# A change to a kernel

A Trainium2 kernel in Tile. Each change is traced through the code before it is run; then its result is given, and at the end why.

## The inputs

From the reference program:

~~~python
D_MODEL = 2048
BATCH = 1
SEQ = 256
DEPTH = 2
HEAD_DIM = 128
ROPE_THETA = 10000.0
GRID_W = 64
BLOCK = 128
EPS = 1e-6
NEG_INF = -1e30
A_HEADS = 4
A_KV = 2
A_WINDOW = 128
B_HEADS = 4
B_KV = 4
B_PATTERNS = ((128, 1), (512, 4), (2048, 16))
C_HEADS = 4
C_KV = 2
D_HEADS = 4
D_KV = 4
NA_ROWS = 8
NA_COLS = 16
MIXER_HEADS = ((A_HEADS, A_KV), (B_HEADS, B_KV), (C_HEADS, C_KV), (D_HEADS, D_KV))
N_BRANCH = 4
BRANCH_W = A_HEADS * HEAD_DIM
IN_COLS = sum((2 * h + 2 * kv) * HEAD_DIM for h, kv in MIXER_HEADS)
kernel_name = "hybrid_gated_parallel_mixers_encoder"
_drawn_inputs = setup_inputs
def setup_inputs(seed: int = 0) -> dict:
    key = jax.random.key(seed)
    ks = jax.random.split(key, 14)
    nrm = jax.random.normal
    f32 = jnp.float32
    return {
        "x": nrm(ks[0], (BATCH, SEQ, D_MODEL), f32),
        "c": nrm(ks[1], (BATCH, D_MODEL), f32),
        "norm_g": 1.0 + 0.02 * nrm(ks[2], (DEPTH, D_MODEL), f32),
        "w_ada": nrm(ks[3], (DEPTH, D_MODEL, 3 * D_MODEL), f32) * D_MODEL ** -0.5,
        "b_ada": 0.01 * nrm(ks[4], (DEPTH, 3 * D_MODEL), f32),
        "w_in": nrm(ks[5], (DEPTH, D_MODEL, IN_COLS), f32) * D_MODEL ** -0.5,
        "a_sink": nrm(ks[6], (DEPTH, A_HEADS), f32),
        "c_q_norm": 1.0 + 0.02 * nrm(ks[7], (DEPTH, HEAD_DIM), f32),
        "c_k_norm": 1.0 + 0.02 * nrm(ks[8], (DEPTH, HEAD_DIM), f32),
        "d_rel_bias": 0.1 * nrm(ks[9], (DEPTH, D_HEADS, 2 * NA_ROWS - 1, 2 * NA_COLS - 1), f32),
        "w_gate_merge": nrm(ks[10], (DEPTH, D_MODEL, N_BRANCH * D_MODEL), f32) * D_MODEL ** -0.5,
        "w_branch": nrm(ks[11], (DEPTH, N_BRANCH, BRANCH_W, D_MODEL), f32) * BRANCH_W ** -0.5,
        "w_out": nrm(ks[12], (DEPTH, D_MODEL, D_MODEL), f32) * D_MODEL ** -0.5,
        "final_g": 1.0 + 0.02 * nrm(ks[13], (D_MODEL,), f32),
    }
def setup_inputs(seed=0):
    import zlib
    import numpy as np
    out = dict(_drawn_inputs(seed))
    spreads = {}
    factors = {'norm_g': 4.406,
     'b_ada': 4.149,
     'a_sink': 8.0,
     'c_q_norm': 8.0,
     'c_k_norm': 8.0,
     'd_rel_bias': 5.105,
     'final_g': 2.791}
    for name, (base, spread) in spreads.items():
        noise = np.random.default_rng([zlib.crc32(name.encode()), seed]).standard_normal(out[name].shape)
        drawn = base * np.exp(spread * noise) if base else spread * noise
        out[name] = __import__('jax').numpy.asarray(drawn.astype(out[name].dtype))
    for name, factor in factors.items():
        out[name] = (out[name] * factor).astype(out[name].dtype)
    return out
~~~

## The kernel

This version passes the check below.

~~~python
import math
from contextlib import ExitStack
import numpy as np
import concourse.bass as bass
import concourse.tile as tile
from concourse import mybir
from concourse._compat import with_exitstack
F32 = mybir.dt.float32
F32R = mybir.dt.float32r
AF = mybir.ActivationFunctionType
ALU = mybir.AluOpType
AX = mybir.AxisListType
P = 128
DM = 2048
SEQ = 256
DEPTH = 2
HD = 128
NT = SEQ // P
KT = DM // P
CH = 512
NCH = DM // CH
EPS = 1e-6
NEG = -1e30
SCALE = HD ** -0.5
GRID_W = 64
NA_ROWS, NA_COLS = 8, 16
ADA_GROUPS = ((2, 3, 3, 4, 4), (4, 4, 4, 4))
START_ORDER = (0, 1, 2, 9, 8, 7, 6, 5, 4, 3, 13, 12, 11, 10)
BRANCHES = ((4, 2, 0), (4, 4, 3), (4, 2, 7), (4, 4, 10))
@with_exitstack
def trunk_kernel(ctx: ExitStack, tc: tile.TileContext, a, out):
    nc = tc.nc
    def pool(name, bufs, **kw):
        return ctx.enter_context(tc.tile_pool(name=name, bufs=bufs, **kw))
    PSUM = bass.MemoryType.PSUM
    const = pool("const", 1)
    wraw = pool("wraw", 3)
    wsp = pool("wsp", 3)
    big = pool("big", 1)
    adap = pool("adap", 2)
    qkp = pool("qkp", 2)
    one = pool("one", 1)
    two = pool("two", 2)
    sm = pool("sm", 4)
    ps_acc = pool("ps_acc", 4, space=PSUM)
    ps_s = pool("ps_s", 1, space=PSUM)
    ps_t = pool("ps_t", 2, space=PSUM)
    def load_const(name, shape, src):
        t = const.tile(shape, F32, name=name)
        nc.scalar.dma_start(t, src)
        return t
    ident = load_const("ident", [P, P], a["ident"])
    ones = const.tile([P, P], F32, name="ones")
    nc.gpsimd.memset(ones, 1.0)
    ccol = load_const("ccol", [P, KT], a["c"])
    csil = const.tile([P, KT], F32, name="csil")
    nc.scalar.activation(csil, ccol, AF.Silu)
    cb = const.tile([P, DM], F32, name="cb")
    crow = one.tile([1, DM], F32, name="gate")
    nc.sync.dma_start(crow, a["c_row"])
    for q in range(NCH):
        ps = ps_t.tile([P, 4, P], F32, name="T").rearrange("p a b -> p (a b)")
        nc.tensor.matmul(ps, ones[0:1, :], crow[:, q * CH:(q + 1) * CH], start=True, stop=True)
        nc.scalar.activation(cb[:, q * CH:(q + 1) * CH], ps, AF.Silu)
    def late_consts():
        return (load_const("rope1", [P, 2, NT, HD // 2], a["rope1"]),
                load_const("mask_a", [P, SEQ + P], a["mask_a"]), load_const("mask_b", [P, SEQ + P], a["mask_b"]))
    rope1 = mask_a = mask_b = None
    xscr = nc.dram_tensor("x_scratch", [NT, P, DM], F32, kind="Internal").ap()
    hold = []
    def load_w(src):
        raw = wraw.tile([P, 4, CH], F32, name="wr")
        tc.keep_in_program_order(nc.sync.dma_start(raw, src))
        if hold:
            hold[1] -= 1
            if hold[1] < 1:
                hold.clear()
        parts = []
        for h in range(2):
            hi = wsp.tile([P, 2, CH], F32R, name="wh", bufs=4)
            lo = wsp.tile([P, 2, CH], F32R, name="wl", bufs=4)
            r = raw[:, 2 * h:2 * h + 2, :]
            nc.scalar.copy(hi, r)
            if hold and (h or hold[1] < 2):
                with tc.issue_after(hold[0]):
                    nc.vector.tensor_sub(lo, r, hi.bitcast(F32))
            else:
                nc.vector.tensor_sub(lo, r, hi.bitcast(F32))
            parts += [(hi[:, 0, :], lo[:, 0, :]), (hi[:, 1, :], lo[:, 1, :])]
        return parts
    def split_to(dst_h, dst_l, src):
        nc.scalar.copy(dst_h, src)
        return nc.vector.tensor_sub(dst_l, src, dst_h.bitcast(F32))
    def mm3(ps, xh, xl, w, start, stop):
        wh, wl = w
        nc.tensor.matmul(ps, xh, wh, start=start, stop=False)
        nc.tensor.matmul(ps, xh, wl, start=False, stop=False)
        nc.tensor.matmul(ps, xl, wh, start=False, stop=stop)
    side = []
    def advance():
        while side:
            try:
                next(side[0])
                return
            except StopIteration:
                side.pop(0)
    def finish(done):
        while not done():
            advance()
    def dense(actT, srcs, skew=False):
        ps = [ps_acc.tile([P, CH], F32, name="acc") for _ in range(NT)]
        n = 4 * len(srcs)
        body = srcs[:2] if skew else srcs
        for kg, src in enumerate(body):
            w = load_w(src)
            background()
            for j in range(4):
                k = 4 * kg + j
                for t in range(NT):
                    mm3(ps[t], actT[t][0][:, k, :], actT[t][1][:, k, :], w[j], k == 0, k == n - 1)
            advance()
        if skew:
            w = load_w(srcs[2]) + load_w(srcs[3])
            for t in range(NT):
                for k in range(8, n):
                    mm3(ps[t], actT[t][0][:, k, :], actT[t][1][:, k, :], w[k - 8], False, k == n - 1)
        return ps
    def rsqrt(dst, src, n, mul):
        v = sm.tile([P, 8], F32, name="rs_v")[:, :n]
        nc.vector.tensor_scalar(v, src, mul, EPS, op0=ALU.mult, op1=ALU.add)
        s = sm.tile([P, 8], F32, name="rs_s")[:, :n]
        nc.scalar.activation(s, v, AF.Sqrt)
        y = sm.tile([P, 8], F32, name="rs_y")[:, :n]
        nc.vector.reciprocal(y, s)
        t = sm.tile([P, 8], F32, name="rs_t")[:, :n]
        nc.vector.tensor_mul(t, y, y)
        nc.vector.tensor_mul(t, t, v)
        nc.vector.tensor_scalar(t, t, -0.5, 1.5, op0=ALU.mult, op1=ALU.add)
        nc.vector.tensor_mul(dst, y, t)
    pending = []
    credit = [0.0, 0.0]
    def background():
        credit[0] += credit[1]
        while credit[0] >= 1.0:
            credit[0] -= 1.0
            if pending:
                pending.pop(0)()
    def ada_load(src, early=False):
        if early:
            raw = two.tile([P, 2048], F32, name="yT")
        else:
            raw = wraw.tile([P, 4, CH], F32, name="wr").rearrange("p a b -> p (a b)")
        tc.keep_in_program_order(nc.sync.dma_start(raw, src))
        return raw
    def ada_norm(l, early):
        shift = one.tile([P, KT], F32, name="shift", bufs=2)
        gs = one.tile([P, KT], F32, name="gs", bufs=2)
        bcol = one.tile([P, 2, KT], F32, name="bcol", bufs=2)
        nc.scalar.dma_start(bcol, a["b_cols"][l])
        g = one.tile([P, KT], F32, name="gcol", bufs=2)
        nc.scalar.dma_start(g, a["g_cols"][l])
        groups = []
        c0 = 0
        for m in ADA_GROUPS[l]:
            steps = []
            for i in range(2 * m):
                def step(i=i, m=m, c0=c0):
                    raw = ada_load(a["w_ada_n"][l, 2 * c0 + i], early and i % 2 == 0)
                    k = c0 + i // 2
                    nc.vector.scalar_tensor_tensor(raw, raw, 1.0, cb, op0=ALU.mult, op1=ALU.mult,
                                                   accum_out=(shift if i % 2 else gs)[:, k:k + 1])
                    if i == 2 * m - 1:
                        c = slice(c0, c0 + m)
                        nc.vector.tensor_add(gs[:, c], gs[:, c], bcol[:, 1, c])
                        nc.vector.scalar_tensor_tensor(gs[:, c], gs[:, c], 1.0, g[:, c], op0=ALU.add, op1=ALU.mult)
                        nc.vector.tensor_add(shift[:, c], shift[:, c], bcol[:, 0, c])
                steps.append(step)
            groups.append((c0, m, steps))
            c0 += m
        return gs, shift, groups
    def ada_gate(l):
        box = {}
        steps = []
        for q in range(NCH):
            for kb in range(4):
                def step(q=q, kb=kb):
                    if kb == 0:
                        if q:
                            total(q - 1)
                        else:
                            box["gate"] = one.tile([P, DM], F32, name="gate")
                            nc.scalar.dma_start(box["gate"], a["b_gate"][l:l + 1, :].to_broadcast([P, DM]))
                        acc = box["acc"] = adap.tile([P, CH], F32, name="ada_acc")
                    acc = box["acc"]
                    raw = ada_load(a["w_ada_g"][l, kb, q].rearrange("p a b -> p (a b)"), False)
                    for j in range(4):
                        k = 4 * kb + j
                        r = raw[:, j * CH:(j + 1) * CH]
                        if k == 0:
                            nc.vector.tensor_scalar(acc, r, csil[:, 0:1], None, op0=ALU.mult)
                        else:
                            nc.vector.scalar_tensor_tensor(acc, r, csil[:, k:k + 1], acc, op0=ALU.mult, op1=ALU.add)
                steps.append(step)
        def total(q):
            ps = ps_t.tile([P, 4, P], F32, name="T").rearrange("p a b -> p (a b)")
            nc.tensor.matmul(ps, ones, box["acc"], start=True, stop=True)
            g = box["gate"][:, q * CH:(q + 1) * CH]
            nc.vector.tensor_add(g, ps, g)
            if q == NCH - 1:
                box["done"] = True
        steps.append(lambda: total(NCH - 1))
        return box, steps
    def act_tiles():
        return [(big.tile([P, KT, P], F32R, name=f"aT_h{t}"), big.tile([P, KT, P], F32R, name=f"aT_l{t}"))
                for t in range(NT)]
    def normed(hT, x, rstd, gs, shift, c0, m, act):
        for t in range(NT):
            xn = two.tile([P, CH], F32, name="xn", tag="t2k", bufs=4)[:, :m * P]
            src = x[t][:, c0 * P:(c0 + m) * P]
            if act:
                nc.scalar.activation(xn, src, AF.Copy, scale=rstd[t])
            else:
                nc.vector.tensor_scalar(xn, src, rstd[t], None, op0=ALU.mult)
            ps = ps_t.tile([P, 4, P], F32, name="T")
            for j in range(m):
                nc.tensor.transpose(ps[:, j, :], xn[:, j * P:(j + 1) * P], ident)
            hf = two.tile([P, 4, P], F32, name="hf", tag="t2k", bufs=4)
            for j in range(m):
                k = c0 + j
                if act or j % 2:
                    nc.scalar.activation(hf[:, j, :], ps[:, j, :], AF.Identity, scale=gs[:, k:k + 1],
                                         bias=shift[:, k:k + 1])
                else:
                    nc.vector.tensor_scalar(hf[:, j, :], ps[:, j, :], gs[:, k:k + 1], shift[:, k:k + 1],
                                            op0=ALU.mult, op1=ALU.add)
            ins = split_to(hT[t][0][:, c0:c0 + m, :], hT[t][1][:, c0:c0 + m, :], hf[:, :m, :]).ins
            if not act and c0 == 0 and t == 0:
                hold[:] = [ins, 3]
    def rope(dst, src, t, nh):
        cos, sin = (rope1[:, i, t, None, :].to_broadcast([P, nh, HD // 2]) for i in range(2))
        t1 = two.tile([P, 4, HD], F32, name="rp1", tag="t2k", bufs=4)[:, :nh, :]
        t2 = two.tile([P, 4, HD], F32, name="rp2", tag="t2k", bufs=4)[:, :nh, :]
        lo, hi = slice(0, HD // 2), slice(HD // 2, HD)
        for d in (lo, hi):
            nc.vector.tensor_mul(t1[:, :, d], src[:, :, d], cos)
        nc.vector.tensor_mul(t2[:, :, lo], src[:, :, hi], sin)
        nc.vector.tensor_mul(t2[:, :, hi], src[:, :, lo], sin)
        nc.vector.tensor_sub(dst[:, :, lo], t1[:, :, lo], t2[:, :, lo])
        nc.vector.tensor_add(dst[:, :, hi], t1[:, :, hi], t2[:, :, hi])
    def axial_rope(dst, src, t, nh, tab):
        cos, sin = tab[:, 0, t, :], tab[:, 1, t, :]
        t1 = two.tile([P, 4, HD], F32, name="rp1", tag="t2k", bufs=4)[:, :nh, :]
        t2 = two.tile([P, 4, HD], F32, name="rp2", tag="t2k", bufs=4)[:, :nh, :]
        nc.vector.tensor_mul(t1, src, cos[:, None, :].to_broadcast([P, nh, HD]))
        e = HD // 4
        for b in range(2):
            for s in range(2):
                o = b * 2 * e
                d = slice(o + s * e, o + (s + 1) * e)
                f = slice(o + (1 - s) * e, o + (2 - s) * e)
                nc.vector.tensor_mul(t2[:, :, d], src[:, :, f], sin[:, None, d].to_broadcast([P, nh, e]))
        nc.vector.tensor_add(dst, t1, t2)
    def to_heads(dstT, src, t, nh):
        ps = ps_t.tile([P, 4, P], F32, name="T")
        for h in range(nh):
            nc.tensor.transpose(ps[:, h, :], src[:, h, :], ident)
        nc.scalar.copy(dstT[:, :, t * P:(t + 1) * P], ps[:, :nh, :])
    def head_norm(src, nh):
        ss = sm.tile([P, 8], F32, name="hn_ss")[:, :nh]
        junk = two.tile([P, CH], F32, name="hn_j", tag="t2k", bufs=4)[:, :HD]
        for h in range(nh):
            nc.scalar.activation(junk, src[:, h, :], AF.Square, accum_out=ss[:, h:h + 1])
        r = sm.tile([P, 8], F32, name="hn_r")[:, :nh]
        rsqrt(r, ss, nh, 1.0 / HD)
        return r
    def heads_state(nkv):
        return {
            "qT": qkp.tile([P, 4, SEQ], F32, name="qT"),
            "kT": qkp.tile([P, nkv, SEQ], F32, name=f"kT{nkv}", bufs=1),
            "v": qkp.tile([P, NT, nkv * HD], F32, name=f"v{nkv}", bufs=1),
            "sg": qkp.tile([P, NT, 4 * HD], F32, name="sg"),
        }
    def put_gate(st, src):
        for t in range(NT):
            nc.scalar.activation(st["sg"][:, t, :], src[t], AF.Silu)
    def put_v(st, src):
        for t in range(NT):
            w = src[t].shape[-1]
            nc.scalar.copy(st["v"][:, t, :w], src[t])
    def put_qk(n, dstT, src, nh, ctab, gi, in_sbuf):
        rots = []
        for t in range(NT):
            s = src[t].rearrange("p (h d) -> p h d", d=HD)
            if n == 3 and in_sbuf:
                rots.append(s)
                continue
            rot = two.tile([P, 4, HD], F32, name="rot", tag="t2k", bufs=4)[:, :nh, :]
            if n == 3:
                nc.scalar.copy(rot, s)
            elif n == 2:
                r = head_norm(s, nh)
                axial_rope(rot, s, t, nh, ctab[gi])
                nc.vector.tensor_mul(rot, rot, r[:, :, None].to_broadcast([P, nh, HD]))
            else:
                rope(rot, s, t, nh)
            rots.append(rot)
        def stages():
            for t in range(NT):
                to_heads(dstT[:, :nh, :], rots[t], t, nh)
            yield
        side.append(stages())
    def inproj(l, n, hT, ctab, given=None):
        nh, nkv, c0 = BRANCHES[n]
        st = given.pop("st", None) if given else None
        if st is None:
            st = heads_state(nkv)
        def chunk(c):
            if given and c in given:
                return given[c]
            return dense(hT, [a["w_in"][l - 1, kg, c0 + c] for kg in range(4)])
        put_gate(st, chunk(2 if nkv == 2 else 3))
        if nkv == 4:
            src = chunk(2)
            if src is not None:
                put_v(st, src)
        src = chunk(1)
        if nkv == 2:
            put_v(st, [s[:, 2 * HD:] for s in src])
        put_qk(n, st["kT"], [s[:, :nkv * HD] for s in src], nkv, ctab, 1, bool(given))
        put_qk(n, st["qT"], chunk(0), nh, ctab, 0, bool(given))
        return st
    def start(x, stats, ada, hT):
        gs, shift, groups = ada
        sa, sb = heads_state(2), heads_state(4)
        S = ps_s.tile([P, 2, NT, SEQ], F32, name="S").rearrange("p a t k -> p a (t k)")
        res = [[S[:, t, :] for t in range(NT)], [ps_acc.tile([P, CH], F32, name="acc") for _ in range(NT)]]
        pc = [one.tile([P, 2, NT, CH], F32, name=nm) for nm in ("gate", "dbias")]
        flat = lambda x: x.rearrange("p a b -> p (a b)").rearrange("p (a b) -> p a b", a=NT)
        part = {2: sa["sg"], 6: sb["sg"], 5: sb["v"], 4: flat(sb["kT"]), 3: flat(sb["qT"]),
                10: pc[0][:, 0], 11: pc[0][:, 1], 12: pc[1][:, 0], 13: pc[1][:, 1]}
        late = {}
        units = [0, [], []]
        anchor = [None]
        def weight():
            i = units[0]
            if i % 4 == 0 and i:
                units[1] = load_w(a["w_start"][i // 4])
            units[0] += 1
            return units[1][i % 4]
        def chunk(c, k0, m):
            w = [weight() for _ in range(m)]
            if c < 2:
                for j in range(m):
                    for t in range(NT):
                        mm3(res[c][t], hT[t][0][:, k0 + j, :], hT[t][1][:, k0 + j, :], w[j],
                            k0 + j == 0, k0 + j == KT - 1)
                return
            if c in (7, 8, 9) and not late:
                pq = two.tile([P, 2, NT, CH], F32, name="yT")
                late.update({9: pq[:, 0], 8: pq[:, 1], 7: two.tile([P, NT, CH], F32, name="pr")})
                part.update(late)
            for t in range(NT):
                ps = ps_acc.tile([P, CH], F32, name="acc")
                for j in range(m):
                    mm3(ps, hT[t][0][:, k0 + j, :], hT[t][1][:, k0 + j, :], w[j], j == 0, j == m - 1)
                dst = part[c][:, t, :]
                if k0 == 0:
                    anchor[0] = nc.scalar.copy(dst, ps).ins
                else:
                    nc.vector.tensor_add(dst, ps, dst)
        for s in groups[0][2]:
            s()
        units[1] = load_w(a["w_start"][0])
        rstd = [inv_rms(ss, inv_rms_head(ss)) for ss in stats]
        for g, (k0, m, _) in enumerate(groups):
            normed(hT, x, rstd, gs, shift, k0, m, True)
            if g + 1 == len(groups):
                break
            steps = list(groups[g + 1][2])
            n, done = len(steps), 0
            for i, c in enumerate(START_ORDER):
                while done < min(n, -(-(i + 1) * n // 12)):
                    steps[done]()
                    done += 1
                chunk(c, k0, m)
        for c in START_ORDER[:3]:
            chunk(c, k0, m)
        def rest():
            for c in START_ORDER[3:]:
                chunk(c, k0, m)
                advance()
        tiles = lambda x: [x[:, t, :] for t in range(NT)]
        A = {"st": sa, 0: res[0], 1: res[1], 2: tiles(part[2])}
        B = {"st": sb, 0: tiles(part[3]), 1: tiles(part[4]), 2: None, 3: tiles(part[6])}
        C = {i: tiles(part[7 + i]) for i in range(3)}
        D = {i: tiles(part[10 + i]) for i in range(4)}
        return A, B, C, D, rest, anchor[0]
    def attention(n, st, dbias, sink, out):
        nkv = BRANCHES[n][1]
        heads = [[(2 * hp + j, 2 * hp + j if nkv == 4 else hp) for j in range(2)] for hp in range(2)]
        prs, rds = [], []
        for hp in range(2):
            S = ps_s.tile([P, 2, NT, SEQ], F32, name="S")
            for j, (h, kv) in enumerate(heads[hp]):
                for t in range(NT):
                    nc.tensor.matmul(S[:, j, t, :], st["qT"][:, h, t * P:(t + 1) * P], st["kT"][:, kv, :],
                                     start=True, stop=True)
            mx = sm.tile([P, 2, NT], F32, name="mx")
            nm = sm.tile([P, 2, NT], F32, name="nm")
            pr = two.tile([P, 2, NT, SEQ], F32, name="pr")
            if n == 2:
                nc.vector.tensor_reduce(mx, S, axis=AX.X, op=ALU.max)
                nc.vector.tensor_scalar(nm, mx, -SCALE, None, op0=ALU.mult)
                src, sc = S, SCALE
            else:
                if n == 3:
                    nc.vector.scalar_tensor_tensor(pr.rearrange("p h t k -> p (h t k)"),
                                                   S.rearrange("p h t k -> p (h t k)"), SCALE,
                                                   dbias[:, 2 * hp:2 * hp + 2].rearrange("p h t k -> p (h t k)"),
                                                   op0=ALU.mult, op1=ALU.add)
                else:
                    m = mask_a if n == 0 else mask_b
                    for t in range(NT):
                        bias = m[:, None, (1 - t) * P:(1 - t) * P + SEQ].to_broadcast([P, 2, SEQ])
                        nc.vector.scalar_tensor_tensor(pr[:, :, t, :], S[:, :, t, :], SCALE, bias,
                                                       op0=ALU.mult, op1=ALU.add)
                nc.vector.tensor_reduce(mx, pr, axis=AX.X, op=ALU.max)
                if n == 0:
                    sk = sink[:, 2 * hp:2 * hp + 2, None].to_broadcast([P, 2, NT])
                    nc.vector.tensor_max(mx, mx, sk)
                nc.vector.tensor_scalar(nm, mx, -1.0, None, op0=ALU.mult)
                src, sc = pr, 1.0
            den = sm.tile([P, 2, NT], F32, name="den")
            for j in range(2):
                for t in range(NT):
                    nc.scalar.activation(pr[:, j, t, :], src[:, j, t, :], AF.Exp, bias=nm[:, j, t:t + 1], scale=sc,
                                         accum_out=den[:, j, t:t + 1])
            if n == 0:
                es = sm.tile([P, 2, NT], F32, name="es")
                nc.vector.tensor_add(es, sk, nm)
                nc.scalar.activation(es, es, AF.Exp)
                nc.vector.tensor_add(den, den, es)
            rd = sm.tile([P, 2, NT], F32, name="rd")
            nc.vector.reciprocal(rd, den)
            prs.append(pr)
            rds.append(rd)
            yield
        for hp in range(2):
            pTs = []
            for j in range(2):
                pp = ps_t.tile([P, 4, P], F32, name="T")
                for t in range(NT):
                    for kt in range(NT):
                        nc.tensor.transpose(pp[:, 2 * t + kt, :], prs[hp][:, j, t, kt * P:(kt + 1) * P], ident)
                pT = two.tile([P, 4, P], F32, name="pT")
                nc.scalar.copy(pT, pp)
                pTs.append(pT)
            yield
            O = ps_t.tile([P, 4, P], F32, name="T")
            for j, (h, kv) in enumerate(heads[hp]):
                for t in range(NT):
                    for kt in range(NT):
                        nc.tensor.matmul(O[:, 2 * j + t, :], pTs[j][:, 2 * t + kt, :],
                                         st["v"][:, kt, kv * HD:(kv + 1) * HD],
                                         start=kt == 0, stop=kt == NT - 1)
            for j, (h, kv) in enumerate(heads[hp]):
                for t in range(NT):
                    y = st["sg"][:, t, h * HD:(h + 1) * HD]
                    nc.vector.scalar_tensor_tensor(y, O[:, 2 * j + t, :], rds[hp][:, j, t:t + 1], y,
                                                   op0=ALU.mult, op1=ALU.mult)
            yield
        yt = two.tile([P, NT, 2, 4, P], F32R, name="yT")
        for t in range(NT):
            ps = ps_t.tile([P, 4, P], F32, name="T")
            for h in range(4):
                nc.tensor.transpose(ps[:, h, :], st["sg"][:, t, h * HD:(h + 1) * HD], ident)
            split_to(yt[:, t, 0], yt[:, t, 1], ps)
        out[n] = [(yt[:, t, 0], yt[:, t, 1]) for t in range(NT)]
        yield
    def merge(l, n, hT, yT, M):
        for q in range(NCH):
            g = dense(hT, [a["w_gate_merge"][l, kg, 4 * n + q] for kg in range(4)])
            sig = []
            for t in range(NT):
                s = M[t][:, q * CH:(q + 1) * CH] if n == 0 else two.tile([P, CH], F32, name="sig", tag="t2k", bufs=4)
                nc.scalar.activation(s, g[t], AF.Sigmoid)
                sig.append(s)
            pj = dense(yT, [a["w_branch"][l, n, q]])
            for t in range(NT):
                m = M[t][:, q * CH:(q + 1) * CH]
                if n == 0:
                    nc.vector.tensor_mul(m, pj[t], m)
                else:
                    tmp = two.tile([P, CH], F32, name="mtmp", tag="t2k", bufs=4)
                    nc.vector.tensor_mul(tmp, pj[t], sig[t])
                    nc.vector.tensor_add(m, m, tmp)
    def c_tables(l):
        tabs = []
        ropea = two.tile([P, 2, NT, HD], F32, name="ropea", tag="t2k", bufs=4)
        nc.scalar.dma_start(ropea, a["ropea"])
        gains = two.tile([P, 2, HD], F32, name="gains", tag="t2k", bufs=4)
        for gi, name in enumerate(("c_q_norm", "c_k_norm")):
            g = gains[:, gi, :]
            nc.scalar.dma_start(g, a[name][l:l + 1, :].to_broadcast([P, HD]))
            tab = one.tile([P, 2, NT, HD], F32, name=f"ctab{gi}")
            nc.gpsimd.tensor_mul(tab[:, 0], ropea[:, 0], g[:, None, :].to_broadcast([P, NT, HD]))
            for b in range(2):
                for s in range(2):
                    d = slice(64 * b + 32 * s, 64 * b + 32 * s + 32)
                    f = slice(64 * b + 32 * (1 - s), 64 * b + 32 * (1 - s) + 32)
                    nc.gpsimd.tensor_mul(tab[:, 1, :, d], ropea[:, 1, :, d],
                                         g[:, None, f].to_broadcast([P, NT, 32]))
            tabs.append(tab)
        return tabs
    x, rstd = [], []
    for t in range(NT):
        xt = big.tile([P, DM], F32, name=f"xm{t}")
        nc.sync.dma_start(xt, a["x"][t * P:(t + 1) * P, :])
        x.append(xt)
    def square(ss, xc, q):
        junk = two.tile([P, CH], F32, name="pr")
        nc.scalar.activation(junk, xc, AF.Square, accum_out=ss[:, q:q + 1])
    def inv_rms_head(ss):
        tot = sm.tile([P, 1], F32, name="sst")
        nc.vector.tensor_reduce(tot, ss[:, :NCH - 1], axis=AX.X, op=ALU.add)
        nc.vector.tensor_scalar(tot, tot, 1.0 / DM, EPS, op0=ALU.mult, op1=ALU.add)
        return tot
    def inv_rms(ss, head):
        ir = sm.tile([P, 8], F32, name="ir")
        s, v, y, t, r = (ir[:, i:i + 1] for i in range(5))
        nc.scalar.activation(s, ss[:, NCH - 1:NCH], AF.Sqrt, scale=1.0 / DM, bias=head)
        nc.vector.scalar_tensor_tensor(v, ss[:, NCH - 1:NCH], 1.0 / DM, head, op0=ALU.mult, op1=ALU.add)
        nc.vector.reciprocal(y, s)
        nc.vector.scalar_tensor_tensor(t, y, y, v, op0=ALU.mult, op1=ALU.mult)
        nc.vector.tensor_scalar(t, t, -0.5, 1.5, op0=ALU.mult, op1=ALU.add)
        nc.vector.tensor_mul(r, y, t)
        return r
    def layer_consts(l):
        sink = one.tile([P, 4], F32, name="sink", bufs=2)
        nc.scalar.dma_start(sink, a["a_sink"][l:l + 1, :].to_broadcast([P, 4]))
        return c_tables(l), sink
    def load_bias(l):
        dbias = one.tile([P, 4, NT, SEQ], F32, name="dbias")
        nc.scalar.dma_start(dbias, a["d_bias"][l])
        return dbias
    stats = []
    for t in range(NT):
        ss = sm.tile([P, 8], F32, name="ss")
        for q in range(NCH):
            square(ss, x[t][:, q * CH:(q + 1) * CH], q)
        stats.append(ss)
    ada = ada_norm(0, True)
    for l in range(DEPTH):
        hT = act_tiles()
        if l == 0:
            A, B, C, D, rest, anchor = start(x, stats, ada, hT)
            with tc.issue_after(anchor):
                rope1, mask_a, mask_b = late_consts()
                ctab, sink = layer_consts(l)
                nxt = ada_norm(1, False)
            norm_steps = [s for g in nxt[2] for s in g[2]]
            gate_box, steps = ada_gate(l)
            pending.extend(norm_steps[:24] + steps + norm_steps[24:])
            credit[1] = 0.56
        else:
            gs, shift, groups = ada
            for c0, m, _ in groups:
                normed(hT, x, rstd, gs, shift, c0, m, False)
            ctab, sink = layer_consts(l)
            gate_box, steps = ada_gate(l)
            pending.extend(steps)
            credit[:] = [-1.0, 0.2]
            A = B = C = D = None
        yT = {}
        def attend(n, st, dbias=None):
            side.append(attention(n, st, dbias, sink, yT))
        def merged(n):
            finish(lambda: n in yT)
            merge(l, n, hT, yT.pop(n), M)
        attend(0, inproj(l, 0, hT, ctab, A))
        if l == 0:
            rest()
            finish(lambda: 0 in yT)
            stc = inproj(l, 2, hT, ctab, C)
        attend(1, inproj(l, 1, hT, ctab, B))
        M = [big.tile([P, DM], F32, name=f"xm{t}") for t in range(NT)]
        merged(0)
        attend(2, stc if l == 0 else inproj(l, 2, hT, ctab))
        finish(lambda: 1 in yT)
        if l == 0:
            st = inproj(l, 3, hT, ctab, D)
            dbias = load_bias(l)
            attend(3, st, dbias)
            merged(1)
        else:
            merged(1)
            dbias = load_bias(l)
            attend(3, inproj(l, 3, hT, ctab), dbias)
        merged(2)
        merged(3)
        while "done" not in gate_box:
            pending.pop(0)()
        gate = gate_box["gate"]
        if l == 0:
            ada = nxt
        mT = act_tiles()
        for q in range(NCH):
            for t in range(NT):
                ps = ps_t.tile([P, 4, P], F32, name="T")
                for j in range(4):
                    o = (4 * q + j) * P
                    nc.tensor.transpose(ps[:, j, :], M[t][:, o:o + P], ident)
                c = slice(4 * q, 4 * q + 4)
                split_to(mT[t][0][:, c, :], mT[t][1][:, c, :], ps)
        xold = a["x"].rearrange("(t p) d -> t p d", p=P) if l == 0 else xscr
        x = [big.tile([P, DM], F32, name=f"xm{t}") for t in range(NT)]
        last = l + 1 == DEPTH
        if last:
            fg = one.tile([P, DM], F32, name="dbias")
            nc.scalar.dma_start(fg, a["final_g"].to_broadcast([P, DM]))
        ss = [sm.tile([P, 8], F32, name="ss") for _ in range(NT)]
        rstd, head = [None] * NT, [None] * NT
        for q in range(NCH):
            while q == NCH - 1 and pending:
                pending.pop(0)()
            c = slice(q * CH, (q + 1) * CH)
            xr = []
            for t in range(NT):
                r = two.tile([P, CH], F32, name="pT")
                nc.scalar.dma_start(r, xold[t, :, c])
                xr.append(r)
            ps = dense(mT, [a["w_out"][l, kg, q] for kg in range(4)], skew=q == NCH - 1)
            for t in range(NT):
                tmp = two.tile([P, CH], F32, name="mtmp", tag="t2k", bufs=4)
                nc.vector.tensor_mul(tmp, ps[t], gate[:, c])
                nc.vector.tensor_add(x[t][:, c], tmp, xr[t])
                square(ss[t], x[t][:, c], q)
                if not last:
                    nc.scalar.dma_start(xscr[t, :, c], x[t][:, c])
                if q == 0 and t == 0:
                    pre = sm.tile([P, 1], F32, name="pre")
                    nc.scalar.activation(pre, ss[0][:, 0:1], AF.Sqrt)
                if q == NCH - 2:
                    head[t] = inv_rms_head(ss[t])
                if q == NCH - 1:
                    rstd[t] = inv_rms(ss[t], head[t])
                if last:
                    nc.vector.tensor_mul(x[t][:, c], x[t][:, c], fg[:, c])
                if last and q == NCH - 1:
                    for h in range(NCH):
                        c = slice(h * CH, (h + 1) * CH)
                        nc.vector.tensor_scalar(x[t][:, c], x[t][:, c], rstd[t], None, op0=ALU.mult)
                        (nc.sync if h % 2 else nc.scalar).dma_start(out[t * P:(t + 1) * P, c], x[t][:, c])
def _rope_tables(pos, dim):
    inv = np.float32(10000.0) ** (-np.arange(0, dim, 2, dtype=np.float32) / np.float32(dim))
    ang = pos.astype(np.float32)[:, None] * inv[None, :].astype(np.float32)
    ang = np.concatenate([ang, ang], axis=-1)
    sin = np.sin(ang)
    sin[:, :dim // 2] *= -1.0
    return np.cos(ang).astype(np.float32), sin.astype(np.float32)
def _tokens(tab):
    return np.ascontiguousarray(np.swapaxes(tab.reshape(NT, P, *tab.shape[1:]), 0, 1))
def _constants():
    pos = np.arange(SEQ)
    c1, s1 = _rope_tables(pos, HD)
    cr, sr = _rope_tables(pos // GRID_W, HD // 2)
    cc, sc = _rope_tables(pos % GRID_W, HD // 2)
    ca, sa = np.concatenate([cr, cc], -1), np.concatenate([sr, sc], -1)
    d = np.abs(np.arange(P)[:, None] + P - np.arange(SEQ + P)[None, :])
    mask_a = np.where(d <= 128, 0.0, NEG).astype(np.float32)
    count = np.zeros(d.shape, np.int64)
    for window, dil in ((128, 1), (512, 4), (2048, 16)):
        count += (d % dil == 0) & (d // dil <= (window // 2) // dil)
    mask_b = np.where(count > 0, np.log(np.maximum(count, 1)), NEG).astype(np.float32)
    return {
        "ident": np.eye(P, dtype=np.float32),
        "rope1": np.ascontiguousarray(np.stack([_tokens(c1), _tokens(s1)], 1)[..., HD // 2:]),
        "ropea": np.ascontiguousarray(np.stack([_tokens(ca), _tokens(sa)], 1)),
        "mask_a": mask_a,
        "mask_b": mask_b,
    }
def _blocks(w):
    *lead, K, N = w.shape
    n = len(lead)
    w = w.reshape(*lead, K // 512, 4, P, N // CH, CH)
    return np.ascontiguousarray(w.transpose(*range(n), n, n + 3, n + 2, n + 1, n + 4))
def _ada_norm_blocks(w):
    wt = np.swapaxes(w[:, :, :2 * DM].reshape(-1, DM, 2, KT, P)[:, :, ::-1], 1, -1)
    return np.ascontiguousarray(wt.transpose(0, 3, 2, 1, 4)).reshape(-1, 2 * KT, P, DM)
def _start_blocks(w):
    w = w.reshape(KT, P, -1, CH)
    parts, k0 = [], 0
    for m in ADA_GROUPS[0]:
        parts += [w[k, :, c] for c in START_ORDER for k in range(k0, k0 + m)]
        k0 += m
    return np.ascontiguousarray(np.stack(parts).reshape(-1, 4, P, CH).transpose(0, 2, 1, 3))
def _columns(v):
    return np.ascontiguousarray(np.swapaxes(v.reshape(*v.shape[:-1], KT, P), -1, -2))
def _d_bias(rel):
    rows = SEQ // GRID_W
    kr, kc = min(NA_ROWS, rows), min(NA_COLS, GRID_W)
    r, col = np.arange(rows), np.arange(GRID_W)
    start = np.clip(r - kr // 2, 0, rows - kr)
    assert kr == rows and not start.any()
    cs = np.clip(col - kc // 2, 0, GRID_W - kc)
    mask = (col[None, :] >= cs[:, None]) & (col[None, :] < cs[:, None] + kc)
    dr = r[None, :] - r[:, None] + NA_ROWS - 1
    dc = np.clip(col[None, :] - col[:, None], -(NA_COLS - 1), NA_COLS - 1) + NA_COLS - 1
    b = rel[:, :, dr[:, None, :, None], dc[None, :, None, :]]
    b = np.where(mask[None, None, None, :, None, :], b, np.float32(NEG))
    L, H = rel.shape[:2]
    b = b.reshape(L, H, NT, P, SEQ).astype(np.float32)
    return np.ascontiguousarray(b.transpose(0, 3, 1, 2, 4))
def kernel(**inputs):
    import concourse.bacc as _bacc
    from concourse.bass_utils import run_bass_kernel_spmd as _run
    i = {k: np.asarray(v) for k, v in inputs.items()}
    L = i["norm_g"].shape[0]
    b_ada = i["b_ada"].reshape(L, 3, DM)
    arrays = {
        "x": np.ascontiguousarray(i["x"].reshape(SEQ, DM)),
        "c_row": np.ascontiguousarray(i["c"].reshape(1, DM)),
        "c": _columns(i["c"].reshape(DM)),
        "g_cols": _columns(i["norm_g"]),
        "b_cols": np.ascontiguousarray(np.swapaxes(_columns(b_ada[:, :2]), 1, 2)),
        "b_gate": np.ascontiguousarray(b_ada[:, 2]),
        "w_ada_n": _ada_norm_blocks(i["w_ada"]),
        "w_ada_g": _blocks(i["w_ada"][:, :, 2 * DM:]),
        "w_start": _start_blocks(i["w_in"][0]),
        "w_in": _blocks(i["w_in"][1:]),
        "w_gate_merge": _blocks(i["w_gate_merge"]),
        "w_branch": _blocks(i["w_branch"])[:, :, 0],
        "w_out": _blocks(i["w_out"]),
        "a_sink": np.ascontiguousarray(i["a_sink"]),
        "c_q_norm": np.ascontiguousarray(i["c_q_norm"]),
        "c_k_norm": np.ascontiguousarray(i["c_k_norm"]),
        "d_bias": _d_bias(i["d_rel_bias"]),
        "final_g": np.ascontiguousarray(i["final_g"].reshape(1, DM)),
        **_constants(),
    }
    nc = _bacc.Bacc("TRN2", target_bir_lowering=False, num_devices=1)
    aps, feed = {}, {}
    for name, arr in arrays.items():
        feed[f"in_{name}"] = arr
        aps[name] = nc.dram_tensor(f"in_{name}", arr.shape, mybir.dt.from_np(arr.dtype), kind="ExternalInput").ap()
    out = nc.dram_tensor("out_0", (SEQ, DM), F32, kind="ExternalOutput").ap()
    with tile.TileContext(nc) as tc:
        trunk_kernel(tc, aps, out)
    r = _run(nc, [feed], core_ids=[0])
    return np.asarray(r.results[0]["out_0"]).reshape(1, SEQ, DM)
~~~

## The check

Each version is built for the chip and then run in the instruction-level simulator with its race detector on. The run must end, and the outputs must be finite and agree with the reference within bounds. A version can fail by a data race, a semaphore race, a deadlock, NaN or inf, wrong values, a read of memory that it has not written, or a refusal by the build. The simulator fills memory that was never written with NaN and refuses most reads of bytes that still belong to an earlier tile. Tile gives a tile its slot at its first write; tiles of one tag take their slots in the order in which the code first writes them, while other ready work may be reordered; a deadlock over slots is found when the kernel is built. The race detector takes semaphore waits and drains, with what follows from them, as order. Queue order serves between TensorE's matmuls and transposes, except in the row-tile case below; on another engine it does not order a compute instruction's write after an earlier compute instruction's read, whatever the distance. It also counts as data races, when nothing orders them, two engines on one PSUM bank and 32-partition quadrant, reads included; two matmuls from different row tiles of one tiling mode into one bank and quadrant; and two Pool instructions in which different Q7 cores both read or both write the same 16 partitions, the cores being counted from each operand's start partition. A wait on an engine's compute instruction covers its earlier compute instructions. Most reads of SBUF or PSUM bytes last written under another tensor's name are refused, padding included.

## Change 1, to the kernel above

~~~diff
--- before.py
+++ after.py
@@ -260,11 +260,25 @@
                 f = slice(o + (1 - s) * e, o + (2 - s) * e)
                 nc.vector.tensor_mul(t2[:, :, d], src[:, :, f], sin[:, None, d].to_broadcast([P, nh, e]))
         nc.vector.tensor_add(dst, t1, t2)
-    def to_heads(dstT, src, t, nh):
-        ps = ps_t.tile([P, 4, P], F32, name="T")
-        for h in range(nh):
-            nc.tensor.transpose(ps[:, h, :], src[:, h, :], ident)
-        nc.scalar.copy(dstT[:, :, t * P:(t + 1) * P], ps[:, :nh, :])
+    turns = [0]
+    def turn(srcs):
+        ms = [math.prod(src.shape[1:]) // P for src in srcs]
+        n = sum(ms)
+        tw = two.tile([P, 4, 8, 32], F32, name="tw")
+        tw = tw.rearrange("p j b r -> p (j b r)")[:, :4 * n * 32].rearrange("p (j b r) -> p j b r", j=4, b=n)
+        b = 0
+        for m, src in zip(ms, srcs):
+            nc.vector.transpose(tw[:, :, b:b + m, :].rearrange("p j b r -> p b j r"), src)
+            b += m
+        turns[0] += 1
+        sc = nc.dram_tensor(f"turn_{turns[0]}", [P, 4 * n * 32], F32, kind="Internal").ap()
+        nc.gpsimd.dma_start(sc, tw.rearrange("p j b r -> p (j b r)"))
+        return sc.rearrange("(i c) (j b r) -> j c i (b r)", i=4, j=4, r=32)
+    def turned(dst, back, b0=0):
+        m = dst.shape[2]
+        for j in range(4):
+            nc.gpsimd.dma_start(dst[32 * j:32 * j + 32].rearrange("p i b r -> p i (b r)"),
+                                back[j][:, :, 32 * b0:32 * (b0 + m)])
     def head_norm(src, nh):
         ss = sm.tile([P, 8], F32, name="hn_ss")[:, :nh]
         junk = two.tile([P, CH], F32, name="hn_j", tag="t2k", bufs=4)[:, :HD]
@@ -276,39 +290,42 @@
     def heads_state(nkv):
         return {
             "qT": qkp.tile([P, 4, SEQ], F32, name="qT"),
-            "kT": qkp.tile([P, nkv, SEQ], F32, name=f"kT{nkv}", bufs=1),
+            "kT": qkp.tile([P, 4, NT * nkv, 32], F32, name=f"kT{nkv}", bufs=1),
             "v": qkp.tile([P, NT, nkv * HD], F32, name=f"v{nkv}", bufs=1),
             "sg": qkp.tile([P, NT, 4 * HD], F32, name="sg"),
         }
     def put_gate(st, src):
         for t in range(NT):
             nc.scalar.activation(st["sg"][:, t, :], src[t], AF.Silu)
+        st["gate"] = turn([st["sg"][:, :, h * HD:(h + 1) * HD] for h in range(4)])
     def put_v(st, src):
         for t in range(NT):
             w = src[t].shape[-1]
             nc.scalar.copy(st["v"][:, t, :w], src[t])
-    def put_qk(n, dstT, src, nh, ctab, gi, in_sbuf):
+    def put_qk(n, dstT, src, nh, ctab, gi):
         rots = []
         for t in range(NT):
             s = src[t].rearrange("p (h d) -> p h d", d=HD)
-            if n == 3 and in_sbuf:
+            if n == 3:
                 rots.append(s)
                 continue
             rot = two.tile([P, 4, HD], F32, name="rot", tag="t2k", bufs=4)[:, :nh, :]
-            if n == 3:
-                nc.scalar.copy(rot, s)
-            elif n == 2:
+            if n == 2:
                 r = head_norm(s, nh)
                 axial_rope(rot, s, t, nh, ctab[gi])
                 nc.vector.tensor_mul(rot, rot, r[:, :, None].to_broadcast([P, nh, HD]))
             else:
                 rope(rot, s, t, nh)
             rots.append(rot)
-        def stages():
+        back = turn(rots)
+        if gi:
+            turned(dstT, back)
+        else:
+            raw = two.tile([P, 4, 8, 32], F32, name="pT")
+            turned(raw, back)
             for t in range(NT):
-                to_heads(dstT[:, :nh, :], rots[t], t, nh)
-            yield
-        side.append(stages())
+                nc.scalar.copy(dstT[:, :, t * P:(t + 1) * P].rearrange("p h (i r) -> p h i r", i=4),
+                               raw[:, :, 4 * t:4 * t + 4, :].rearrange("p i h r -> p h i r"))
     def inproj(l, n, hT, ctab, given=None):
         nh, nkv, c0 = BRANCHES[n]
         st = given.pop("st", None) if given else None
@@ -326,8 +343,8 @@
         src = chunk(1)
         if nkv == 2:
             put_v(st, [s[:, 2 * HD:] for s in src])
-        put_qk(n, st["kT"], [s[:, :nkv * HD] for s in src], nkv, ctab, 1, bool(given))
-        put_qk(n, st["qT"], chunk(0), nh, ctab, 0, bool(given))
+        put_qk(n, st["kT"], [s[:, :nkv * HD] for s in src], nkv, ctab, 1)
+        put_qk(n, st["qT"], chunk(0), nh, ctab, 0)
         return st
     def start(x, stats, ada, hT):
         gs, shift, groups = ada
@@ -336,7 +353,8 @@
         res = [[S[:, t, :] for t in range(NT)], [ps_acc.tile([P, CH], F32, name="acc") for _ in range(NT)]]
         pc = [one.tile([P, 2, NT, CH], F32, name=nm) for nm in ("gate", "dbias")]
         flat = lambda x: x.rearrange("p a b -> p (a b)").rearrange("p (a b) -> p a b", a=NT)
-        part = {2: sa["sg"], 6: sb["sg"], 5: sb["v"], 4: flat(sb["kT"]), 3: flat(sb["qT"]),
+        flatk = lambda x: flat(x.rearrange("p i b r -> p i (b r)"))
+        part = {2: sa["sg"], 6: sb["sg"], 5: sb["v"], 4: flatk(sb["kT"]), 3: flat(sb["qT"]),
                 10: pc[0][:, 0], 11: pc[0][:, 1], 12: pc[1][:, 0], 13: pc[1][:, 1]}
         late = {}
         units = [0, [], []]
@@ -398,12 +416,16 @@
     def attention(n, st, dbias, sink, out):
         nkv = BRANCHES[n][1]
         heads = [[(2 * hp + j, 2 * hp + j if nkv == 4 else hp) for j in range(2)] for hp in range(2)]
-        prs, rds = [], []
+        pTs = []
+        yield
+        yield
         for hp in range(2):
             S = ps_s.tile([P, 2, NT, SEQ], F32, name="S")
             for j, (h, kv) in enumerate(heads[hp]):
                 for t in range(NT):
-                    nc.tensor.matmul(S[:, j, t, :], st["qT"][:, h, t * P:(t + 1) * P], st["kT"][:, kv, :],
+                    nc.tensor.matmul(S[:, j, t, :].rearrange("p (s i r) -> p s i r", s=NT, i=4),
+                                     st["qT"][:, h, t * P:(t + 1) * P],
+                                     st["kT"].rearrange("p i (s k) r -> p s k i r", s=NT)[:, :, kv],
                                      start=True, stop=True)
             mx = sm.tile([P, 2, NT], F32, name="mx")
             nm = sm.tile([P, 2, NT], F32, name="nm")
@@ -442,41 +464,32 @@
                 nc.vector.tensor_add(den, den, es)
             rd = sm.tile([P, 2, NT], F32, name="rd")
             nc.vector.reciprocal(rd, den)
-            prs.append(pr)
-            rds.append(rd)
+            for j in range(2):
+                for t in range(NT):
+                    nc.vector.tensor_scalar(pr[:, j, t, :], pr[:, j, t, :], rd[:, j, t:t + 1], None, op0=ALU.mult)
+            pT = two.tile([P, 4, 8, 32], F32, name="pT")
+            turned(pT, turn([pr.rearrange("p j t k -> p (j t k)")]))
+            pTs.append(pT)
             yield
+        yt = two.tile([P, NT, 2, 4, P], F32R, name="yT")
+        yield
         for hp in range(2):
-            pTs = []
-            for j in range(2):
-                pp = ps_t.tile([P, 4, P], F32, name="T")
-                for t in range(NT):
-                    for kt in range(NT):
-                        nc.tensor.transpose(pp[:, 2 * t + kt, :], prs[hp][:, j, t, kt * P:(kt + 1) * P], ident)
-                pT = two.tile([P, 4, P], F32, name="pT")
-                nc.scalar.copy(pT, pp)
-                pTs.append(pT)
-            yield
+            g = two.tile([P, 4, 4, 32], F32, name="gT", bufs=1)
+            turned(g, st["gate"], 4 * hp)
             O = ps_t.tile([P, 4, P], F32, name="T")
             for j, (h, kv) in enumerate(heads[hp]):
-                for t in range(NT):
-                    for kt in range(NT):
-                        nc.tensor.matmul(O[:, 2 * j + t, :], pTs[j][:, 2 * t + kt, :],
-                                         st["v"][:, kt, kv * HD:(kv + 1) * HD],
-                                         start=kt == 0, stop=kt == NT - 1)
-            for j, (h, kv) in enumerate(heads[hp]):
-                for t in range(NT):
-                    y = st["sg"][:, t, h * HD:(h + 1) * HD]
-                    nc.vector.scalar_tensor_tensor(y, O[:, 2 * j + t, :], rds[hp][:, j, t:t + 1], y,
-                                                   op0=ALU.mult, op1=ALU.mult)
+                p = pTs[hp].rearrange("p i (b s) r -> p s b i r", s=NT)
+                for kt in range(NT):
+                    nc.tensor.matmul(O[:, 2 * j:2 * j + 2, :].rearrange("p t (i r) -> p t i r", i=4),
+                                     st["v"][:, kt, kv * HD:(kv + 1) * HD], p[:, kt, 2 * j:2 * j + 2],
+                                     start=kt == 0, stop=kt == NT - 1)
+            y = two.tile([P, 4, P], F32, name="y", tag="t2k", bufs=4)
+            nc.vector.tensor_mul(y.rearrange("p b (i r) -> p b i r", i=4),
+                                 O.rearrange("p b (i r) -> p b i r", i=4), g.rearrange("p i b r -> p b i r"))
+            hi, lo = (yt[:, :, i, 2 * hp:2 * hp + 2, :].rearrange("p t h q -> p h t q") for i in range(2))
+            split_to(hi, lo, y.rearrange("p (h t) q -> p h t q", h=2))
             yield
-        yt = two.tile([P, NT, 2, 4, P], F32R, name="yT")
-        for t in range(NT):
-            ps = ps_t.tile([P, 4, P], F32, name="T")
-            for h in range(4):
-                nc.tensor.transpose(ps[:, h, :], st["sg"][:, t, h * HD:(h + 1) * HD], ident)
-            split_to(yt[:, t, 0], yt[:, t, 1], ps)
         out[n] = [(yt[:, t, 0], yt[:, t, 1]) for t in range(NT)]
-        yield
     def merge(l, n, hT, yT, M):
         for q in range(NCH):
             g = dense(hT, [a["w_gate_merge"][l, kg, 4 * n + q] for kg in range(4)])
@@ -738,7 +751,7 @@
         "final_g": np.ascontiguousarray(i["final_g"].reshape(1, DM)),
         **_constants(),
     }
-    nc = _bacc.Bacc("TRN2", target_bir_lowering=False, num_devices=1)
+    nc = _bacc.Bacc("TRN2", target_bir_lowering=False, num_devices=1, dynamic_dma_scratch_size=1024)
     aps, feed = {}, {}
     for name, arr in arrays.items():
         feed[f"in_{name}"] = arr
~~~

### Trace

1. Hunks in order.
   - `to_heads` is replaced by `turn` and `turned`. This adds tag `tw` in `two`, DVE transposes, one DRAM tensor `turn_N` per call, and one store and four loads on the gpsimd queue.
   - `heads_state`: `kT` becomes `[P, 4, NT*nkv, 32]`.
   - `put_gate` also turns the gate into DRAM. `put_qk` emits its work at once instead of as a side stage, and uses tag `pT` for `raw`.
   - `inproj` drops an argument. `start` gains `flatk`.
   - `attention`: new score access patterns, normalisation before the turn, `pT` doubled in size, new tag `gT`, transposed `O`, and `yt` written per head pair.
   - The builder gets `dynamic_dma_scratch_size=1024`.

2. Does `turn` followed by `turned` make a true transpose? The Trainium skill's VectorE page says the DVE transposes 32×32 blocks in place in the grid, not the whole 128×128. For block (i, b, j), `tw[32i+c, j, b, r] = src[32i+r, 128b+32j+c]`. The store puts this at row `(i c)`, column `(j b r)`. `back[j][c, i, 32b+r]` reads it, and `turned` writes it to `dst[32j+c, i, b, r]`. First element: i=j=0, c=r=0 gives `dst[0,0,b,0] = src[0,128b]`. Middle: i=2, r=5, j=1, c=7 gives `dst[39,2,b,5] = src[69,128b+39]`. Last: `dst[127,3,b,31] = src[127,128b+127]`. Feature is on partitions and token is 32i+r, so the DRAM pass completes what the blocks alone lack.

3. Sizes per call. k with nkv=2: two sources of `[P,2,128]`, m=2, n=4, so the `tw` prefix is 512 floats, all written before the store. k with nkv=4, q, gate and probabilities: n=8, 1024 floats, the full tile. The store covers all of `turn_N`, so no load meets unwritten bytes. For `kT`, `dst.shape[2]` is NT·nkv = n, and for the gate `b0=4*hp`, m=4 gives columns 0..127 and 128..255 of 256. All are in bounds.

4. Operand legality. The transpose input is SBUF, or a PSUM `acc` tile for branch 3 of layer 1; VectorE may read one PSUM input. Output goes to SBUF `tw`. The views have a partition dimension plus at most three more. The input view `[P,m,128]` or `[P,1024]` and the output `[P,m,4,32]` have equal element counts; whether the builder demands equal shapes is not printed. DMA touches only SBUF and DRAM. Each load starts at partition 32j and takes partitions from dim 0, so the DMA page's warning on partition-stepping later dims is not triggered.

5. Is the DRAM round trip ordered? Both DMAs go through the gpsimd queue, and the skill says the same queue does not order a read after a write, so a semaphore wait is required. The store and loads name the same tensor `turn_N`, whose accesses Tile traces as it does `xscr`, which layer 0 writes and layer 1 reads. Each call uses a fresh name, so no reuse hazard arises. Nothing printed takes these tensors out of dependency tracking.

6. q path: `raw` b = 4t+h. The copy for t=0 takes b 0..3 and for t=1 takes b 4..7, permuted to `[p,h,i,r]`, into `qT[:, h, 128t+32i+r]`. For branch 1 of layer 0, raw q and k sit in `qT` and `kT4` themselves; `rope` reads both token tiles into `rot` before the overwriting writes, so the write-after-read edge is in program order. `flatk` maps `[4,8,32]` to `[2,512]`, the same bytes and the same tile name.

7. Scores: `kT` b = t·nkv+kv, and `(s k)` with s=2 agrees. The moving view `[P,2,4,32]` has 256 elements, and the output column is 128s+32i+r, the key token. Each matmul is complete in itself inside one bank. Mask columns therefore keep their order.

8. Output: probabilities have b = 4j+2t+kt. `(b s)` gives b'=2j+t, s=kt; slice `2j:2j+2` supplies both query tiles. Stationary `v[:, kt, head]` has tokens on partitions. `O[d, 2j+t, q]` sums over kt=0,1. The start flag of j=1 clears the bank's bits after j=0's pair is finished, and clears no data, so j=0 survives.

9. Gate order: sources h=0..3, each with t=0,1, give b=2h+t; for hp=1, b 4..7 match `O` index 2j+t. `y` is h-major; `split_to` targets are permuted to `p h t q`. Normalisation by `rd` before P·V equals the old scaling after it. All four heads of `yt` are written before `out[n]`.

10. Could `raw` and the two live `pT` tiles block on two slots? Layer 1 branch 1: four dense calls give 16 advances, whereas attention 0 ends at its eighth, so its readers precede that `raw`. Branch 2 follows `merged(0)`, with 20 advances. Layer 0: `finish` completes attention 0 before C; B's `raw` comes before attention 1 starts; attention 1 ends within `merged(0)`; attention 2 has not started when D's `raw` is written. No third live tile occurs.

11. The immediate `kT` writes with bufs=1: C's `kT2` follows attention 0, D's `kT4` follows `finish(lambda: 1 in yT)`, and layer 1's writes come after `merged(2)` and `merged(3)`; branches 2 and 3 there follow attentions 0 and 1. `pr` now frees sooner than before, which matters because `late` holds one slot. `gT` at bufs=1 waits only for the previous product, and `yt` takes the `yT` slot beside `pq`. t2k has at most `rot`, `rp1`, `rp2`, `rot` together, and `sig` pairs leave two slots for `y`. No cycle appears.

12. Space: `tw` 2×4096 = 8192, `gT` 2048, `pT` growth 2×2048 = 4096; total 14336 bytes. If the default scratch is the 16 KiB the skill gives, setting 1024 frees 15360. Since the earlier version fits, this one has 1024 bytes more room. Does a small ring choke? Each load has 32×4 = 128 runs, each store 128 rows; per engine about 9 descriptors a side. At 16 bytes, 1024×16 ring bytes hold 1024 descriptors over the 16 engines, about 64 each, still well above this.

13. Weighing: layout, slots and space close. The riskiest new access is the load of `turn_N` after its store, closed by Tile's dependency on the single tensor that `nc.gpsimd.dma_start(sc, ...)` writes. The remaining doubt is the builder's acceptance of the transpose shapes and of the small scratch. The forecast is a pass.

Verdict before the run: it passes the check (chance of passing: 77 in 100).

### Result

The version deadlocked.

~~~text
DeadlockException: Deadlock detected!
Tile gate_7606 (needed by I-7607, InstDMACopy from kernel.py::192) is waiting for a slot of tag 'gate' (without tag= or offset=, a tile's tag is its name) of pool 'one' (bufs=1); all of that tag's slots are held by gate_4948.
Tile dbias_12956 (needed by I-12957, InstDMACopy from kernel.py::633) is waiting for a slot of tag 'dbias' (without tag= or offset=, a tile's tag is its name) of pool 'one' (bufs=1); all of that tag's slots are held by dbias_10737.
Tile yT_4443 (needed by I-4493, InstTensorCopy from kernel.py::92) is waiting for a slot of tag 'yT' (without tag= or offset=, a tile's tag is its name) of pool 'two' (bufs=2); all of that tag's slots are held by yT_3207, yT_4082.
Tile mtmp_4586 (needed by I-4587, InstTensorTensor from kernel.py::508) is waiting for a slot of tag 't2k' of pool 'two' (bufs=4); all of that tag's slots are held by sig_4546, sig_4548, y_4491, y_4542.
Tile pT_6618 (needed by I-6619, InstDMACopy from kernel.py::643) is waiting for a slot of tag 'pT' (without tag= or offset=, a tile's tag is its name) of pool 'two' (bufs=2); all of that tag's slots are held by pT_6453, pT_6455.
Tile acc_4740 (needed by I-4755, InstMatmult from kernel.py::96) is waiting for a slot of tag 'acc' (without tag= or offset=, a tile's tag is its name) of pool 'ps_acc' (bufs=4); all of that tag's slots are held by acc_4550, acc_4551, acc_4592, acc_4593.
Tile wh_4823 (needed by I-4825, InstTensorCopy from kernel.py::83) is waiting for a slot of tag 'wh' (without tag= or offset=, a tile's tag is its name) of pool 'wsp' (bufs=4); all of that tag's slots are held by wh_4744, wh_4748, wh_4789, wh_4793.
Tile wr_4938 (needed by I-4939, InstDMACopy from kernel.py::73) is waiting for a slot of tag 'wr' (without tag= or offset=, a tile's tag is its name) of pool 'wraw' (bufs=3); all of that tag's slots are held by wr_4821, wr_4858, wr_4898.
[cut]
~~~

## Trying a fix

The printed part, which is cut, shows `mtmp_4586` lacking a `t2k` slot: `sig_4546`, `sig_4548`, `y_4491` and `y_4542` hold all four. Both `y` tiles await `split_to` into `yT_4443`, whose two slots `yT_3207` and `yT_4082` hold. Recounted, layer 0's `merged(1)` spends seven advances on attention 2; attention 3 makes `yt` on the twelfth and `y` on the next two. Attention 1's `yt` is still read by `merge`, attention 2's awaits `merged(2)`. `merge` needs `mtmp` to end and release `yT`: a cycle. The change's `tag="t2k"` on `y` set it off; step 11 left out `mtmp`. The waiting product must hold nothing that `merge` needs. Its own `O` in PSUM serves, as the old code's `T` tiles did; no SBUF is added.

~~~diff
--- before.py
+++ after.py
@@ -484,9 +484,8 @@
                                      st["v"][:, kt, kv * HD:(kv + 1) * HD], p[:, kt, 2 * j:2 * j + 2],
                                      start=kt == 0, stop=kt == NT - 1)
-            y = two.tile([P, 4, P], F32, name="y", tag="t2k", bufs=4)
-            nc.vector.tensor_mul(y.rearrange("p b (i r) -> p b i r", i=4),
-                                 O.rearrange("p b (i r) -> p b i r", i=4), g.rearrange("p i b r -> p b i r"))
+            Ov = O.rearrange("p b (i r) -> p b i r", i=4)
+            nc.vector.tensor_mul(Ov, Ov, g.rearrange("p i b r -> p b i r"))
             hi, lo = (yt[:, :, i, 2 * hp:2 * hp + 2, :].rearrange("p t h q -> p h t q") for i in range(2))
-            split_to(hi, lo, y.rearrange("p (h t) q -> p h t q", h=2))
+            split_to(hi, lo, O.rearrange("p (h t) q -> p h t q", h=2))
             yield
         out[n] = [(yt[:, t, 0], yt[:, t, 1]) for t in range(NT)]
~~~

With `y` gone, `sig` and `mtmp` fit the four `t2k` slots, so `merged(1)` can end and free a `yT` slot. Two `O` tiles may hold both `T` slots meanwhile; the gate's first `total` comes only in `merged(2)`, and `merge` uses none. The in-place product has one PSUM input and fp32 output. No SBUF is added. The main risk is a fault that scheduling hid: values from the transposes, the DRAM round trip or the small scratch. Chance of passing: 72 in 100.

The patched version passed the check.

The pass bears out that holding `y` in `t2k` blocked the build. The space doubt and the transpose shapes raised no refusal either; the patched version was not run on a chip. The patch cures the fault and keeps the change's turn. Its price: two waiting `O` tiles can hold both `T` slots until a `yT` slot frees. Calling `attend(3, st, dbias)` after `merged(1)`, as layer 1 does, is another way, untested, and gives up the interleaving of attention 3 with `merged(1)`.

## Why change 1 failed

The deciding rule comes from the check text: a tile takes its slot at its first write, tiles of one tag in the order of the code. A temporary that waits for another tag therefore keeps its slot from every later tile of its own tag, however short that later tile's life.

Before the change the same wait for `yT` existed. Gating was done in place in `st["sg"]`, and `split_to` read a PSUM `T` tile, so no `t2k` slot was held across the wait.

On a chip. The build stops while the instructions are being ordered, so no program exists and nothing reaches a chip.

The trace in hindsight. Step 11 went wrong: "`sig` pairs leave two slots for `y`. No cycle appears." The pairs do fill `bufs=4` exactly, but `tag="t2k"` on `mtmp` in `merge` was left out of the count. Step 11 also did not ask when a `y` frees, and considered `yt` only "beside `pq`", never with the outputs of attentions 1 and 2 unmerged.

Step 10 had the method, counting advances against `pT`, but did not carry it to attention 3 inside `merged(1)`: 5 advances per quarter, with the eighth ending attention 2 and starting attention 3. That count was available in the printed code. Step 13's "layout, slots and space close" rested on step 11 for the slots; the patched version shows that the doubts which step 13 named instead, transpose shapes and the small scratch, were not the obstacle.

To carry over. When a change puts a temporary in a shared tag and its release needs a slot of another tag, count that tag's users in the code interleaved with it, the consumer that frees the other slot included.
